# A change to a kernel

A Trainium2 kernel in Tile for eight cores. Each change is traced through the code before it is run; then its result is given, and at the end why.

## The inputs

From the reference program:

~~~python
D_MODEL = 1024
BATCH = 1
SEQ = 128
DEPTH = 2
DEC_BATCH = 1
DEC_SEQ = 1024
PAST_LEN = 256
GRID_W = 64
N_MIXERS = 2
N_HYENA = (DEPTH + 1) // 2
N_MLA = DEPTH // 2
EPS = 1e-6
HY_WIDTH = D_MODEL
SHORT_CONV = 3
FILTER_BANDS = 16
FILTER_EMB = 1 + 2 * FILTER_BANDS
FILTER_HIDDEN = 64
FAST_DECAY_PCT = 0.3
SLOW_DECAY_PCT = 1.5
DECAY_TARGET = 1e-2
N_HEADS = 16
Q_LORA = 384
KV_LORA = 256
QK_NOPE = 64
QK_ROPE = 32
V_HEAD = 64
ROPE_THETA = 10000.0
Q_BLOCK = 128
MLA_IN = Q_LORA + KV_LORA + QK_ROPE + N_HEADS * V_HEAD
kernel_name = 'hybrid_hyena_mla_diffusion_step'
_drawn_inputs = setup_float32
def setup_float32(seed: int = 0) -> dict:
    key = jax.random.key(0)
    ks = iter(jax.random.split(key, 40))
    f32 = jnp.float32
    def nrm(shape, s=1.0):
        return jax.random.normal(next(ks), shape, f32) * s
    D = D_MODEL
    return {
        'x_prompt': nrm((BATCH, SEQ, D)),
        'x_sample': nrm((DEC_BATCH, DEC_SEQ, D)),
        'cache_ckv': nrm((DEC_BATCH, N_MLA, PAST_LEN, KV_LORA)),
        'cache_kpe': nrm((DEC_BATCH, N_MLA, PAST_LEN, QK_ROPE)),
        'c': nrm((DEC_BATCH, D)),
        'c_ctx': nrm((D,)),
        'norm_w': 1.0 + nrm((DEPTH, D), 0.02),
        'ada_w': nrm((DEPTH, D, 3 * D), 0.5 * D ** -0.5),
        'ada_b': nrm((DEPTH, 3 * D), 0.02),
        'hy_w_in': nrm((N_HYENA, D, 4 * HY_WIDTH), D ** -0.5),
        'hy_conv_w': nrm((N_HYENA, SHORT_CONV, 3 * HY_WIDTH), 0.5),
        'hy_conv_b': nrm((N_HYENA, 3 * HY_WIDTH), 0.02),
        'hy_f_w1': nrm((N_HYENA, FILTER_EMB, FILTER_HIDDEN), FILTER_EMB ** -0.5),
        'hy_f_b1': nrm((N_HYENA, FILTER_HIDDEN), 0.02),
        'hy_f_freq': 1.0 + nrm((N_HYENA, FILTER_HIDDEN), 0.1),
        'hy_f_w2': nrm((N_HYENA, FILTER_HIDDEN, FILTER_HIDDEN), FILTER_HIDDEN ** -0.5),
        'hy_f_b2': nrm((N_HYENA, FILTER_HIDDEN), 0.02),
        'hy_f_w3': nrm((N_HYENA, FILTER_HIDDEN, 2 * HY_WIDTH), FILTER_HIDDEN ** -0.5),
        'hy_f_bias': nrm((N_HYENA, HY_WIDTH), 0.1),
        'hy_w_out': nrm((N_HYENA, HY_WIDTH, D), HY_WIDTH ** -0.5),
        'mla_w_in': nrm((N_MLA, D, MLA_IN), D ** -0.5),
        'mla_q_norm': 1.0 + nrm((N_MLA, Q_LORA), 0.02),
        'mla_w_qb': nrm((N_MLA, Q_LORA, N_HEADS * (QK_NOPE + QK_ROPE)), Q_LORA ** -0.5),
        'mla_kv_norm': 1.0 + nrm((N_MLA, KV_LORA), 0.02),
        'mla_w_kvb': nrm((N_MLA, KV_LORA, N_HEADS * (QK_NOPE + V_HEAD)), KV_LORA ** -0.5),
        'mla_w_o': nrm((N_MLA, N_HEADS * V_HEAD, D), (N_HEADS * V_HEAD) ** -0.5),
        'final_norm': 1.0 + nrm((D,), 0.02),
    }
def setup_float32(seed=0):
    import zlib
    import numpy as np
    out = dict(_drawn_inputs(seed))
    spreads = {}
    factors = {'cache_ckv': 8.0,
     'cache_kpe': 8.0,
     'norm_w': 2.977,
     'hy_conv_b': 8.0,
     'hy_f_b1': 8.0,
     'hy_f_freq': 8.0,
     'hy_f_b2': 8.0,
     'hy_f_bias': 3.347,
     'mla_q_norm': 8.0,
     'mla_kv_norm': 7.321,
     'final_norm': 7.588}
    for name, (base, spread) in spreads.items():
        noise = np.random.default_rng([zlib.crc32(name.encode()), seed]).standard_normal(out[name].shape)
        drawn = base * np.exp(spread * noise) if base else spread * noise
        out[name] = __import__('jax').numpy.asarray(drawn.astype(out[name].dtype))
    for name, factor in factors.items():
        out[name] = (out[name] * factor).astype(out[name].dtype)
    return out
def setup_inputs():
    return {k: jnp.asarray(v).astype(jnp.bfloat16) for k, v in setup_float32(0).items()}
~~~

## The kernel

This version passes the check below. Parts that the changes do not touch are left out, as marked.

~~~python
import math
import ml_dtypes
import numpy as np
import concourse.bass as bass
from concourse import mybir
from concourse.kernels.custom_comms.mesh import tile_mesh_allgather_device, tile_mesh_alltoall_device
AF = mybir.ActivationFunctionType
ALU = mybir.AluOpType
AX = mybir.AxisListType
BF = mybir.dt.bfloat16
H = mybir.dt.float16
F32 = mybir.dt.float32
G8 = [list(range(8))]
EPS = 1e-6
bf16 = ml_dtypes.bfloat16
def input_shard_spec():
    m = ("core_a", "core_b", "hbm")
    return {
        "ada_w": (None, None, m),
        "ada_b": (None, m),
        "hy_f_bias": (None, m),
        "mla_w_qb": (None, None, m),
        "mla_w_kvb": (None, None, m),
    }
def _consts():
    c = {}
    t = np.arange(512)
    m = np.arange(512)
    ke, ko = 2 * m, 2 * m + 1
    kse = np.where(m == 0, 1024, ke)
    ang = lambda tt, k: np.pi * np.outer(2 * tt + 1, k) / 2048.0
    TF = np.stack([np.cos(ang(t, ke)), np.sin(ang(t, kse)), np.cos(ang(t, ko)), np.sin(ang(t, ko))])
    wce = np.where(m == 0, 1.0, 2.0) / 2048.0
    wo = np.full(512, 2.0 / 2048.0)
    TI = np.stack([(TF[0] * wce).T, (TF[1] * wce).T, (TF[2] * wo).T, (TF[3] * wo).T])
    an2 = lambda k: np.pi * np.outer(t, k) / 1024.0
    TH = np.stack([np.cos(an2(ke)), np.sin(an2(ke)), np.cos(an2(ko)), np.sin(an2(ko))])
    lay = lambda T: np.ascontiguousarray(T.reshape(4, 4, 128, 512).transpose(2, 0, 1, 3)).astype(np.float16)
    c["TF"], c["TI"], c["TH"] = lay(TF / 16.0), lay(TI), lay(TH)
    t = np.arange(128)
    k = np.arange(128)
    ks = np.where(k == 0, 128, k)
    angp = lambda kk: np.pi * np.outer(2 * t + 1, kk) / 256.0
    wp = np.where(k == 0, 1.0, 2.0) / 256.0
    P = np.stack(
        [
            np.cos(angp(k)) / 16.0,
            np.sin(angp(ks)) / 16.0,
            (np.cos(angp(k)) * wp).T,
            (np.sin(angp(ks)) * wp).T,
            np.cos(np.pi * np.outer(t, k) / 128.0),
            np.sin(np.pi * np.outer(t, k) / 128.0),
            np.eye(128),
            np.ones((128, 128)),
        ]
    )
    c["PT"] = np.ascontiguousarray(P.transpose(1, 0, 2)).astype(np.float16)
    ex = np.zeros((128, 128))
    ex[:, 0] = (-1.0) ** t
    ex[0, :] = (-1.0) ** k
    P = np.concatenate([P, ex[None]])
    c["PT"] = np.ascontiguousarray(P.transpose(1, 0, 2)).astype(np.float16)
    c["IH"] = np.eye(128).astype(np.float16)
    c["IB"] = np.ascontiguousarray(P[6:8].transpose(1, 0, 2)).astype(bf16)
    def feats(L):
        f32 = np.float32
        tt = np.linspace(0.0, 1.0, L, dtype=f32)[:, None]
        w = (f32(2.0 * math.pi / L) * np.arange(L, dtype=f32))[:, None]
        bands = np.linspace(1e-4, 15, 16, dtype=f32)[None, :]
        z = np.concatenate([tt, np.cos(bands * w), -np.sin(bands * w)], axis=-1).astype(np.float32)
        return z.T
    z = np.concatenate([feats(1024), feats(128)], axis=1)
    z0 = z.astype(bf16)
    z1 = (z - z0.astype(np.float32)).astype(bf16)
    z2 = (z - z0.astype(np.float32) - z1.astype(np.float32)).astype(bf16)
    c["ZF"] = np.concatenate([z0, z1, z2], axis=0)
    mx = math.log(1e-2) / 0.3
    mn = math.log(1e-2) / 1.5
    d = np.abs(np.linspace(mn, mx, 1024, dtype=np.float32)).reshape(8, 128)
    tt = np.concatenate([np.linspace(0.0, 1.0, 1024, dtype=np.float32), np.linspace(0.0, 1.0, 128, dtype=np.float32)])
    c["DC"] = np.exp(-tt[None, None, :] * d[:, :, None]).astype(np.float16)
    inv = (10000.0 ** (-np.arange(0, 16, 2, dtype=np.float32) / 16.0)).astype(np.float32)
    tok = np.arange(1024)
    ar = (tok // 64)[:, None] * inv
    ac = (tok % 64)[:, None] * inv
    a32 = np.concatenate([ar, ar, ac, ac], axis=1).T
    cs = np.stack([np.cos(a32), np.sin(a32)]).astype(np.float32)
# ... lines 88 to 97 left out
def kernel(tc, ins, outs):
    nc = tc.nc
    V, S, T, P = nc.vector, nc.scalar, nc.tensor, nc.gpsimd
    C = {k: nc.inline_tensor(v, name="cst" + k) for k, v in _consts().items()}
    pid = nc.partition_id()
    c128 = bass.ds(pid * 128, 128)
    c16 = bass.ds(pid * 16, 16)
    c64a = bass.ds(pid * 64, 64)
    c64b = bass.ds(pid * 64 + 512, 64)
    with tc.sbuf_pool(name="main", bufs=1) as sb:
        def tl(shape, dt, name):
            return sb.tile(shape, dt, name=name)
        s1cm = tc.sbuf_pool(name="ph1", bufs=1)
        s1 = s1cm.__enter__()
        adaw = [s1.tile([128, 8, 384], BF, name="adaw%d" % l) for l in range(2)]
        small = tl([38, 128], BF, "small")
        small2 = tl([17, 128], BF, "small2")
        IB = tl([128, 2, 128], BF, "IB")
        PT = tl([128, 9, 128], H, "PT")
        IH = tl([128, 128], H, "IH")
        xrA = s1.tile([128, 4, 1024], BF, name="xrA", tag="xrA")
        xrB = s1.tile([128, 5, 1024], BF, name="xrB", tag="xrB")
        xr = lambda a: xrA[:, a, :] if a < 4 else xrB[:, a - 4, :]
        win = s1.tile([128, 8, 4, 128], BF, name="win")
        zf = s1.tile([99, 1152], BF, name="zf")
        fw1 = s1.tile([99, 64], BF, name="fw1")
        fw2 = s1.tile([64, 64], BF, name="fw2")
        fw3 = s1.tile([64, 2, 128], BF, name="fw3")
        fv3 = s1.tile([3, 64], BF, name="fv3")
        fb = s1.tile([1, 128], BF, name="fb")
        dec = s1.tile([128, 1152], H, name="dec")
        xoA = s1.tile([80, 1024], BF, name="xoA", tag="xoA")
        xoB = s1.tile([64, 1024], BF, name="xoB", tag="xoB")
# ... lines 131 to 134 left out
        ckp = tl([128, 2, 32], BF, "ckp")
        wout = tl([128, 8, 1024], BF, "wout")
        wmi = tl([128, 8, 672], BF, "wmi")
        def late_loads():
            nc.sync.dma_start(out=xoA[16:80, :], in_=ins["x_sample"][0][c64a, :])
            nc.sync.dma_start(out=xoA[0:16, :], in_=ins["x_prompt"][0][c16, :])
            nc.sync.dma_start(out=xoB[:], in_=ins["x_sample"][0][c64b, :])
            for t_ in range(2):
                nc.sync.dma_start(
                    out=coT[64 + 32 * t_ : 96 + 32 * t_], in_=C["CO"][bass.ds(pid, 1), :, t_, :].rearrange("a p t -> (a p) t")
                )
            nc.sync.dma_start(out=wqb[:], in_=ins["mla_w_qb"][0].rearrange("(k p) n -> p k n", p=128))
            nc.sync.dma_start(out=wkv[:], in_=ins["mla_w_kvb"][0].rearrange("(k p) n -> p k n", p=128))
            nc.sync.dma_start(out=cck[:], in_=ins["cache_ckv"][0, 0].rearrange("(a p) d -> p a d", p=128))
            nc.sync.dma_start(out=ckp[:], in_=ins["cache_kpe"][0, 0].rearrange("(a p) d -> p a d", p=128))
        def tab(nm):
            t_ = s1.tile([128, 4, 4, 512], H, name=nm, tag="tab", bufs=2)
            nc.sync.dma_start(out=t_[:], in_=C[nm][:])
            return t_
        E = mybir.EngineType
# ... lines 155 to 160 left out
        def xload(i):
            nc.sync.dma_start(
                out=(xrA, xrB)[i // 2][:, 2 * (i % 2) : 2 * (i % 2) + 2, :],
                in_=ins["x_sample"][0][256 * i : 256 * i + 256, :].rearrange("(a p) d -> p a d", p=128),
            )
# ... lines 166 to 186 left out
        A = tl([128, 2, 2, 8], F32, "A")
# ... lines 188 to 191 left out
        with tc.psum_pool(name="ps1", bufs=8) as ps:
            def pb(shape, dt, name):
                return ps.tile(shape, dt, name=name, tag="b")
# ... lines 195 to 201 left out
            def ada_mine(l):
                pa = pb([128, 3, 2], F32, "pa")
                for b in range(3):
                    for k in range(8):
                        T.matmul(
                            pa[:, b, :], lhsT=adaw[l][:, k, b * 128 : (b + 1) * 128], rhs=sc[:, k, :],
                            start=(k == 0), stop=(k == 7),
                        )
                am = tl([128, 3, 2], F32, "am%d" % l)
                ab = vecs[:, rows["ab"] + 3 * l : rows["ab"] + 3 * l + 3]
                V.tensor_tensor(out=am[:], in0=pa[:], in1=ab.unsqueeze(2).to_broadcast([128, 3, 2]), op=ALU.add)
                return am
            ag = [tl([128, 8, 6], F32, "ag%d" % l) for l in range(2)]
            def ada_gather(l, am):
                tile_mesh_allgather_device(
                    tc, ag[l][:], am[:].rearrange("p b c -> p (b c)"), "R p f -> S p R f", replica_groups=G8
                )
            def ada_mods(l):
                agv = ag[l][:].rearrange("p r (b c) -> p r b c", b=3)
                for cnd in range(2):
                    V.tensor_copy(
                        out=mods[:, l, cnd, :].rearrange("p (r b) -> p r b", b=3), in_=agv[:, :, :, cnd]
                    )
                    V.scalar_tensor_tensor(
                        out=A[:, l, cnd, :], in0=mods[:, l, cnd, 8:16], scalar=1.0,
                        in1=vecs[:, rows["nw"] + 8 * l : rows["nw"] + 8 * l + 8], op0=ALU.add, op1=ALU.mult,
                    )
# ... lines 229 to 231 left out
            hT = s1.tile([128, 8, 1152], H, name="hT", tag="hT")
            fv = tl([64, 8], F32, "fv")
            M = 12582912.0
            hd = s1.tile([64, 1152], F32, name="hd", tag="fA")
            nn = s1.tile([64, 1152], F32, name="nn", tag="fB")
            hq = s1.tile([64, 2, 1152], H, name="hq", tag="fC")
            h2 = s1.tile([64, 1152], H, name="h2")
            hh = s1.tile([128, 2, 1156], H, name="hh")
            hp = s1.tile([128, 2, 2, 512], H, name="hp")
            nrm = tl([128, 6], F32, "nrm")
            xh, pxs = {}, {}
            def sq(a):
                jk = s1.tile([128, 1024], BF, name="jk", bufs=1)
                S.activation(jk[:], xr(a), AF.Square, scale=1.0 / 32, accum_out=ss[:, a : a + 1])
                P.tensor_tensor(out=ss[:, a : a + 1], in0=ss[:, a : a + 1], in1=epsc[:], op=ALU.add)
                P.tensor_tensor(out=rr[:, a : a + 1], in0=ss[:, a : a + 1], in1=mhalf[:], op=ALU.pow)
            def nt(a):
                xh[a] = s1.tile([128, 1024], H, name="xh", bufs=2)
                V.tensor_scalar(xh[a][:], xr(a), rr[:, a : a + 1], None, op0=ALU.mult)
                pxs[a] = pb([128, 8, 128], H, "px")
                for k in range(8):
                    T.transpose(pxs[a][:, k, :], xh[a][:, k * 128 : (k + 1) * 128], ident)
            def ev(a):
                V.tensor_copy(out=hT[:, :, a * 128 : (a + 1) * 128], in_=pxs[a][:])
            pf = {}
            def L1mm(i):
                o, w = zc[i]
                pf[i] = pb([64, 512], F32, "pf")
                T.matmul(pf[i][:, 0:w], lhsT=fw1[:], rhs=zf[:, o : o + w], start=True, stop=True)
            def L2mm(i):
                o, w = zc[i]
                pf[i] = pb([64, 512], F32, "pf")
                T.matmul(pf[i][:, 0:w], lhsT=fw2[:], rhs=hq[:, 0, o : o + w], start=True, stop=False)
                T.matmul(pf[i][:, 0:w], lhsT=fw2[:], rhs=hq[:, 1, o : o + w], start=False, stop=True)
            def La(i, b):
                o, w = zc[i]
                S.activation(hd[:, o : o + w], pf[i][:, 0:w], AF.Identity, scale=fv[:, 3:4], bias=fv[:, b : b + 1])
            def Lv(i):
                o, w = zc[i]
                V.tensor_scalar(nn[:, o : o + w], hd[:, o : o + w], M, -M, op0=ALU.add, op1=ALU.add)
                V.tensor_tensor(out=hd[:, o : o + w], in0=hd[:, o : o + w], in1=nn[:, o : o + w], op=ALU.subtract)
            def L1s(i):
                o, w = zc[i]
                S.activation(nn[:, o : o + w], hd[:, o : o + w], AF.Sin, scale=6.283185)
                S.activation(hq[:, 0, o : o + w], hd[:, o : o + w], AF.Sin, scale=6.283185)
                V.tensor_tensor(
                    out=hq[:, 1, o : o + w], in0=nn[:, o : o + w], in1=hq[:, 0, o : o + w], op=ALU.subtract
                )
            def L2s(i):
                o, w = zc[i]
                S.activation(h2[:, o : o + w], hd[:, o : o + w], AF.Sin, scale=6.283185)
            def hhmm(h, i):
                o, w = zc[i]
                pf["h", h, i] = pb([128, 512], F32, "pf")
                T.matmul(pf["h", h, i][:, 0:w], lhsT=fw3[:, h, :], rhs=h2[:, o : o + w], start=True, stop=True)
            def hhv(h, i):
                o, w = zc[i]
                oo = o if o < 1024 else 1028
                V.tensor_tensor(out=hh[:, h, oo : oo + w], in0=pf["h", h, i][:, 0:w], in1=dec[:, o : o + w], op=ALU.mult)
            def habs(h):
                jk = s1.tile([128, 1024], BF, name="jk", bufs=1)
                S.activation(jk[:], hh[:, h, 0:1024], AF.Abs, accum_out=nrm[:, h : h + 1])
                jk = s1.tile([128, 1024], BF, name="jk", bufs=1)
                S.activation(jk[:, 0:128], hh[:, h, 1028:1156], AF.Abs, accum_out=nrm[:, 2 + h : 3 + h])
            def hfold(h):
                for j, op in enumerate((ALU.add, ALU.subtract)):
                    V.tensor_tensor(out=hp[:, j, h, :], in0=hh[:, h, 0:512], in1=hh[:, h, 1024:512:-1], op=op)
# ... lines 299 to 322 left out
            for b in (3, 0):
                nc.sync.dma_start(out=win[:, :, b, :], in_=wsrc[:, :, b, c128])
            nc.sync.dma_start(out=dec[:], in_=C["DC"][bass.ds(pid, 1)].rearrange("a p t -> (a p) t"))
            TH = tab("TH")
            nc.sync.dma_start(out=PT[:], in_=C["PT"][:])
            nc.sync.dma_start(out=fb[:], in_=ins["hy_f_bias"][:, :])
            nc.sync.dma_start(out=adaw[1][:], in_=ins["ada_w"][1].rearrange("(k p) n -> p k n", p=128))
            TF = tab("TF")
            late_loads()
            nc.sync.dma_start(out=wout[:], in_=ins["hy_w_out"][0].rearrange("(k p) n -> p k n", p=128))
            nc.sync.dma_start(out=wmi[:], in_=ins["mla_w_in"][0][:, 0:672].rearrange("(k p) n -> p k n", p=128))
            P.memset(hh[:, :, 1024:1028], 0.0)
            shb = tl([128, 8], H, "shb")
            wins = s1.tile([128, 8, 4, 128], H, name="wins")
            def mkwins(sl):
                for k in range(8):
                    V.tensor_scalar(wins[:, k, sl, :], win[:, k, sl, :], A[:, 0, 0, k : k + 1], None, op0=ALU.mult)
            bias = tl([128, 4], F32, "bias")
            def mkbias(bs):
                pbi = pb([128, 2], F32, "pbi")
                for i, b in enumerate(bs):
                    for k in range(8):
                        T.matmul(
                            pbi[:, i : i + 1], lhsT=win[:, k, b, :], rhs=shb[:, k : k + 1], start=(k == 0), stop=(k == 7)
                        )
                for i, b in enumerate(bs):
                    V.tensor_copy(out=bias[:, b : b + 1], in_=pbi[:, i : i + 1])
# ... lines 350 to 353 left out
            u = s1.tile([128, 3, 1156], H, name="u", tag="xrA")
            for c0, c1 in ((0, 1), (1025, 1027), (1155, 1156)):
                P.memset(u[:, :, c0:c1], 0.0)
            def pmm(b, i):
                o, w = zc[i]
                pf[b, i] = pb([128, 512], F32, "pf")
                for k in range(8):
                    T.matmul(
                        pf[b, i][:, 0:w], lhsT=(wins if o < 1024 else win)[:, k, b, :], rhs=hT[:, k, o : o + w],
                        start=(k == 0), stop=(k == 7),
                    )
            def pev(b, i):
                o, w = zc[i]
                kw = dict(bias=bias[:, b : b + 1]) if o < 1024 else {}
                if b == 3:
                    oo = o if o < 1024 else 1026
                    S.activation(sgt[:, oo : oo + w], pf[b, i][:, 0:w], AF.Silu, **kw)
                else:
                    d = u[:, b, (1 + o if o < 1024 else 1027) :][:, 0:w]
                    S.activation(d, pf[b, i][:, 0:w], AF.Identity, **kw)
            def conv(b, out, m):
                S.activation(out, u[:, b, 1:1155], AF.Identity, scale=vec("cw1", b), bias=vec("cb", b))
                for j in (0, 2):
                    V.scalar_tensor_tensor(
                        out=out, in0=u[:, b, j : j + 1154], scalar=vec("cw%d" % j, b), in1=out, op0=ALU.mult, op1=ALU.add
                    )
                if m is not None:
                    V.tensor_tensor(out=m, in0=m, in1=out, op=ALU.mult)
# ... lines 382 to 395 left out
            UC = s1.tile([128, 4496], H, name="UC", tag="xrB")
# ... lines 397 to 417 left out
            dg = s1.tile([128, 6, 128], H, name="dg")
# ... lines 419 to 427 left out
            TI = s1.tile([128, 4, 4, 512], H, name="TI", tag="hT")
            nc.sync.dma_start(out=TI[:], in_=C["TI"][:])
            ffT = s1.tile([128, 4, 4, 128], H, name="ffT")
# ... lines 431 to 441 left out
            fpT = s1.tile([128, 2, 128], H, name="fpT")
            p = pb([128, 2, 128], F32, "pf")
            e512 = s1.tile([1, 2, 128], H, name="e512")
# ... lines 445 to 455 left out
            HH = s1.tile([128, 2, 2, 4, 128], H, name="HH")
            HB = s1.tile([128, 2, 4, 128], H, name="HB")
            def spectrum(gs):
                for g, src, par, ri, edge in gs:
                    p = pb([128, 4, 128], F32, "pf")
                    for i in range(4):
                        for kt in range(4):
                            T.matmul(
                                p[:, i, :], lhsT=TH[:, g, kt, i * 128 : (i + 1) * 128], rhs=ffT[:, src, kt, :],
                                start=(kt == 0), stop=(kt == 3 and edge is None),
                            )
                        if edge is not None:
                            T.matmul(p[:, i, :], lhsT=sgn, rhs=e512[:, edge, :], start=False, stop=True)
                    S.copy(out=HH[:, par, ri], in_=p[:])
# ... lines 470 to 477 left out
            uvT = s1.tile([128, 2, 4, 128], H, name="uvT", tag="uvT")
# ... lines 479 to 483 left out
            zpT = s1.tile([128, 128], H, name="zpT")
# ... lines 485 to 487 left out
            Hp = s1.tile([128, 3, 128], H, name="Hp")
# ... lines 489 to 499 left out
            Zp = s1.tile([128, 2, 128], H, name="Zp")
            S.copy(out=Zp[:], in_=pz[:])
            Yp = s1.tile([128, 4, 128], H, name="Yp")
# ... lines 503 to 509 left out
            ZZ = s1.tile([128, 2, 2, 512], H, name="ZZ", tag="fA")
            YY = s1.tile([128, 2, 2, 4, 128], H, name="YY", tag="fB")
            m1 = s1.tile([128, 2, 512], H, name="m1", tag="xh", bufs=2)
            m2 = s1.tile([128, 2, 512], H, name="m2", tag="xh", bufs=2)
            def forward(g, src, par, ri):
                p = pb([128, 4, 128], F32, "pf")
                for i in range(4):
                    for kt in range(4):
                        T.matmul(
                            p[:, i, :], lhsT=TF[:, g, kt, i * 128 : (i + 1) * 128], rhs=uvT[:, src, kt, :],
                            start=(kt == 0), stop=(kt == 3),
                        )
                S.copy(out=ZZ[:, par, ri, :], in_=p[:].rearrange("p i c -> p (i c)"))
            def product(par):
                for ci, m_ in ((0, m1), (1, m2)):
                    h_ = HH[:, par] if (ci == 0 or par == 1) else HB[:]
                    V.tensor_tensor(
                        out=m_[:], in0=h_.rearrange("p r i c -> p r (i c)"),
                        in1=ZZ[:, par, ci, :].unsqueeze(1).to_broadcast([128, 2, 512]), op=ALU.mult,
                    )
                yv = YY[:, par].rearrange("p r i c -> p r (i c)")
                V.tensor_tensor(out=yv[:, 0, :], in0=m1[:, 0, :], in1=m2[:, 1, :], op=ALU.subtract)
                V.tensor_tensor(out=yv[:, 1, :], in0=m1[:, 1, :], in1=m2[:, 0, :], op=ALU.add)
# ... lines 533 to 536 left out
            T.matmul(pyp[:], lhsT=Yp[:, 1, :], rhs=PT[:, 3, :], start=False, stop=True)
            for src, n_, o in ((xoA, 80, 0), (xoB, 64, 80)):
                px = pb([128, 8, 80], BF, "px")
                for k in range(8):
                    T.transpose(px[:, k, 0:n_], src[:, k * 128 : (k + 1) * 128], identb[0:n_, 0:n_])
                pxs[o] = px
            V.tensor_tensor(
# ... lines 544 to 548 left out
            for j in range(2):
                for dst, (ri, g) in ((pQ, ((1, 1), (0, 2))[j]), (pP, ((0, 0), (1, 3))[j])):
                    for mt in range(4):
                        T.matmul(
                            dst[:], lhsT=YY[:, j, ri, mt, :], rhs=TI[:, g, mt, :],
                            start=(j == 0 and mt == 0), stop=(j == 1 and mt == 3),
                        )
            Qs = s1.tile([128, 512], F32, name="Qs", tag="fC")
            last_act = S.copy(out=Qs[:], in_=pQ[:])
            yy = s1.tile([128, 2, 512], H, name="yy", tag="uvT")
# ... lines 559 to 565 left out
            tile_mesh_alltoall_device(tc, rcv[:], snd[:], replica_groups=G8)
            for src, n_, o in ((xoA, 80, 0), (xoB, 64, 80)):
                V.tensor_copy(out=xoT[:, :, o : o + n_], in_=pxs[o][:, :, 0:n_])
            ada_mods(1)
            for i, (l, c0) in enumerate(((0, 16), (1, None), (1, 0), (1, 16))):
                for cnd, o, w in ((1, 0, 16), (0, 16, 128)):
                    src = A[:, 1, cnd, :] if c0 is None else mods[:, l, cnd, c0 : c0 + 8]
                    (S.copy if i in (2, 3) else V.tensor_copy)(
                        out=big[:, i, :, o : o + w], in_=src.unsqueeze(2).to_broadcast([128, 8, w])
                    )
        s1cm.__exit__(None, None, None)
        latecm = tc.sbuf_pool(name="late", bufs=1)
        late = latecm.__enter__()
        def tl2(shape, dt, name):
            return late.tile(shape, dt, name=name)
        wmg = late.tile([128, 8, 1024], BF, name="wmg", tag="wmg")
        csT = tl2([96, 2, 1024], F32, "csT")
        wo = tl2([128, 8, 1024], BF, "wo")
        fnb = tl2([128, 1024], BF, "fnb")
        for t_ in (csT[0:1, 0, 0:1], wmg[0:1, 0, 0:1]):
            V.tensor_copy(out=t_, in_=rcv[0:1, 0, 0:1])
        nc.sync.dma_start(out=csT[:], in_=C["CS"][:])
        nc.sync.dma_start(out=wmg[:], in_=ins["mla_w_in"][0][:, 672:1696].rearrange("(k p) n -> p k n", p=128))
        kvg = tl2([128, 8, 3, 144], H, "kvg")
        qg = tl2([128, 8, 3, 144], H, "qg")
        sg2 = tl2([128, 8, 144], H, "sg2")
        groups = ((0, 80), (80, 64))
        gb = tl2([80, 1024], H, "gb")
        gall = tl2([128, 1024], H, "gall")
        x1t = tl2([80, 1024], H, "x1t")
        K = tl2([128, 2, 1408], H, "K")
        Q = tl2([128, 2, 1152], H, "Q")
        VV = tl2([128, 11, 4, 64], H, "VV")
        cT = tl2([128, 2, 256], H, "cT")
        wkn = tl2([128, 2, 128], BF, "wkn")
        wqn = tl2([128, 3, 128], BF, "wqn")
        wqr = tl2([128, 2, 3, 96], BF, "wqr")
        wrk = tl2([128, 8, 64], BF, "wrk")
        kv4 = wmi[:, :, 640:672].rearrange("p k (g t e) -> p k g t e", g=2, t=2)
        wr4 = wrk[:, :, 32:64].rearrange("p k (g t e) -> p k g t e", g=2, t=2)
        P.tensor_copy(out=wrk[:, :, 0:32], in_=wmi[:, :, 640:672])
# ... lines 607 to 610 left out
        f3 = lambda t_: t_[:].rearrange("p r s t -> p r (s t)")
        cccm = tc.collective(replica_groups=G8, shared_outs=[f3(kvg), f3(qg)], sems=2)
        cc = cccm.__enter__()
        P.memset(VV[:, :, 1:3, :], 1.0)
        P.memset(K[32:64, 1, :], 0.0)
# ... lines 616 to 624 left out
        P.tensor_copy(out=wqn[:].rearrange("p k (h c) -> p k h c", h=2), in_=wq4[:, :, :, 0:64])
# ... lines 626 to 641 left out
        BUFS = {"s": 3, "x": 3, "v": 2}
        def pb(shape, dt, name, tag="s"):
            return ps.tile(shape, dt, name=name, tag=tag, bufs=BUFS[tag])
# ... lines 645 to 650 left out
        for a in range(2):
            T.transpose(p[64:96, a * 128 : (a + 1) * 128], ckp[:, a, :], identb)
        V.tensor_copy(out=K[64:96, 0, 1024:1280], in_=p[64:96, :])
        V.tensor_copy(out=K[0:32, 1, 1024:1280], in_=p[64:96, :])
        xa = s2.tile([128, 8, 144], H, name="xa")
        sq = s2.tile([128, 8, 144], BF, name="sq")
        pss = pb([128, 144], F32, "pss", "v")
        def ssum(mp):
            for k in (2 * mp, 2 * mp + 1):
                T.matmul(pss[:], lhsT=ones, rhs=sq[:, k, :], start=(k == 0), stop=(k == 7))
        for mp in range(4):
            p = pb([128, 2, 144], F32, "po", "x")
            ms = slice(2 * mp, 2 * mp + 2)
            for i in range(2):
                for k in range(8):
                    T.matmul(
                        p[:, i, :], lhsT=wout[:, k, (2 * mp + i) * 128 : (2 * mp + i + 1) * 128], rhs=rcv[:, k, :],
                        start=(k == 0), stop=(k == 7),
                    )
            if mp:
                ssum(mp - 1)
            xg = s2.tile([128, 2, 144], H, name="xg", bufs=2)
            V.tensor_tensor(out=xg[:], in0=p[:], in1=big[:, 0, ms, :], op=ALU.mult)
            V.tensor_tensor(out=x1T[:, ms, :], in0=xg[:], in1=xoT[:, ms, :], op=ALU.add)
            S.activation(sq[:, ms, :], x1T[:, ms, :], AF.Square)
            V.tensor_tensor(out=xa[:, ms, :], in0=x1T[:, ms, :], in1=big[:, 1, ms, :], op=ALU.mult)
        ssum(3)
        def rstd(out, p, n):
            S.activation(out, p, AF.Ln, scale=1.0 / n, bias=epsc[:])
            S.activation(out, out, AF.Exp, scale=-0.5)
        r1 = s2.tile([128, 144], F32, name="r1")
        r1b = s2.tile([128, 144], H, name="r1b")
        S.activation(r1[:], pss[:], AF.Ln, scale=1.0 / 1024, bias=epsc[:])
        S.activation(r1b[:], r1[:], AF.Exp, scale=-0.5)
        h2h = [s2.tile([128, 4, 144], H, name="h2%d" % hf) for hf in range(2)]
        for hf in range(2):
            ms = slice(4 * hf, 4 * hf + 4)
            V.tensor_tensor(
                out=h2h[hf][:], in0=xa[:, ms, :], in1=r1b[:].unsqueeze(1).to_broadcast([128, 4, 144]), op=ALU.mult
            )
            V.tensor_tensor(out=h2h[hf][:], in0=h2h[hf][:], in1=big[:, 2, ms, :], op=ALU.add)
        minek = s2.tile([128, 3, 144], H, name="minek")
        P.memset(minek[:, 2, :], 0.0)
        mineq = s2.tile([128, 3, 144], H, name="mineq")
        def mm(p, w):
            for k in range(8):
                T.matmul(p, lhsT=w(k), rhs=h2h[k // 4][:, k % 4, :], start=(k == 0), stop=(k == 7))
        if True:
            lat, rl = {}, {}
            def lat_mm(key, c0, nt, tag):
                lat[key] = pb([128, nt, 144], F32, "po", tag)
                for i in range(nt):
                    mm(lat[key][:, i, :], lambda k: wmi[:, k, c0 + i * 128 : c0 + (i + 1) * 128])
                sq_ = s2.tile([128, nt, 144], BF, name="sq" + key)
                S.activation(sq_[:], lat[key][:], AF.Square)
                return sq_
            def lat_norm(key, sq_, nt, out):
                pr = pb([128, 144], F32, "po", "v")
                for i in range(nt):
                    T.matmul(pr[:], lhsT=ones, rhs=sq_[:, i, :], start=(i == 0), stop=(i == nt - 1))
                r = s2.tile([128, 144], F32, name="r" + key)
                rstd(r[:], pr[:], 128 * nt)
                for i in range(nt):
                    V.scalar_tensor_tensor(
                        out=out[:, i, :], in0=lat[key][:, i, :], scalar=vec(key, i), in1=r[:], op0=ALU.mult, op1=ALU.mult
                    )
            sqq = lat_mm("qn", 0, 3, "s")
            sqk = lat_mm("kn", 384, 2, "x")
            lat_norm("qn", sqq, 3, mineq)
            n1 = cc.remote_dma_broadcast_einops(f3(qg), f2(mineq), remote_sem=cc.sems[1], repeat="R p f -> S p R f")
            p = pb([128, 144], F32, "po", "x")
            mm(p[64:128, :], lambda k: wrk[:, k, :])
            lat_norm("kn", sqk, 2, minek)
            k1 = s2.tile([128, 144], F32, name="k1")
            V.tensor_tensor(out=k1[64:128], in0=p[64:128], in1=coT[64:128], op=ALU.mult)
            V.tensor_copy(out=minek[64:96, 2, :], in_=k1[96:128])
            V.tensor_tensor(out=minek[64:96, 2, :], in0=k1[64:96], in1=minek[64:96, 2, :], op=ALU.add)
            n0 = cc.remote_dma_broadcast_einops(f3(kvg), f2(minek), remote_sem=cc.sems[0], repeat="R p f -> S p R f")
            cc.wait_inc(cc.sems[1], n1, acquire=[f3(qg)])
            cc.wait_inc(cc.sems[0], n0, acquire=[f3(kvg)])
        cccm.__exit__(None, None, None)
        for t_ in (wo[0:1, 0, 0:1], fnb[0:1, 0:1]):
            V.tensor_copy(out=t_, in_=minek[0:1, 1, 0:1])
        nc.sync.dma_start(out=wo[:], in_=ins["mla_w_o"][0].rearrange("(k p) n -> p k n", p=128))
        nc.sync.dma_start(out=fnb[:], in_=ins["final_norm"][:].partition_broadcast(128))
        gg = s2.tile([128, 8, 144], F32, name="gg")
        tg = s2.tile([128, 8, 144], F32, name="tg")
        def gate(mp):
            p = pb([128, 2, 144], F32, "po", "x")
            for i in range(2):
                m = 2 * mp + i
                mm(p[:, i, :], lambda k: wmg[:, k, m * 128 : (m + 1) * 128])
            S.copy(out=gg[:, 2 * mp : 2 * mp + 2, :], in_=p[:])
        def gate_max():
            P.tensor_scalar(tg[:], gg[:], -80.0, None, op0=ALU.max)
        def gate_fin():
            S.activation(tg[:], tg[:], AF.Exp, scale=-1.0)
            S.activation(tg[:], tg[:], AF.Ln, bias=1.0)
            S.activation(tg[:], tg[:], AF.Exp, scale=-1.0)
            P.tensor_tensor(out=sg2[:], in0=tg[:], in1=gg[:], op=ALU.mult)
        def grow(dst, o, w, h):
            p = pb([128, 4, 128], F32, "po", "s")
            for j in range(4):
                T.matmul(p[0:w, j, :], lhsT=big[:, 3, 4 * h + j, o : o + w], rhs=ident, start=True, stop=True)
            S.copy(out=dst[:, h * 512 : (h + 1) * 512], in_=p[0:w].rearrange("p j c -> p (j c)"))
        def xrow():
            p = pb([128, 8, 128], H, "po", "s")
            for k in range(8):
                T.transpose(p[0:80, k, :], x1T[:, k, 0:80], ident)
            S.copy(out=x1t[:], in_=p[0:80].rearrange("p k c -> p (k c)"))
        wog = late.tile([128, 8, 1024], H, name="wog", tag="wmg")
        def fold(*ks):
            for k in ks:
                P.tensor_tensor(out=wog[:, k, :], in0=wo[:, k, :], in1=gall[:], op=ALU.mult)
        o2 = [tl2([128, 8, w], H, "o2%d" % i) for i, (o, w) in enumerate(groups)]
        s3 = late
        stg = s3.tile([128, 3, 128], H, name="stg")
        def ksl(slot, o, w):
            if o < 1024:
                return kvg[:, o // 128 : (o + w) // 128, slot, 16:144]
            if o < 1280:
                return cT[:, slot, o - 1024 : o - 1024 + w]
            return stg[:, slot, o - 1280 : o - 1280 + w]
        def kexp(parts, tag):
            p = pb([128, 512], F32, "pt", tag)
            o0 = parts[0][0]
            w0 = sum(w for _, w in parts)
            for o, w in parts:
                for k in range(2):
                    T.matmul(
                        p[:, o - o0 : o - o0 + w], lhsT=wkn[:, k, :], rhs=ksl(k, o, w), start=(k == 0), stop=(k == 1)
                    )
            return p, o0, w0
        def kput(pk, h, eng):
            p, o0, w0 = pk
            r = slice(64 * h, 64 * h + 64)
            if eng is S:
                S.copy(out=K[r, h, o0 : o0 + w0], in_=p[r, 0:w0])
            else:
                V.tensor_copy(out=K[r, h, o0 : o0 + w0], in_=p[r, 0:w0])
        def krope(h):
            p0 = 64 - 64 * h
            V.tensor_copy(
                out=K[p0 : p0 + 32, h, 0:1024].rearrange("p (r t) -> p r t", r=8), in_=kvg[64:96, :, 2, 16:144]
            )
            V.tensor_copy(out=K[p0 : p0 + 32, h, 1280:1408], in_=stg[64:96, 2, :])
        qt1 = s2.tile([96, 2, 512], H, name="qt1")
        qsl = {0: (16, 64), 512: (80, 64), 1024: (0, 16)}
        def qexp(o, w):
            c0, cw = qsl[o]
            p = pb([128, 512], F32, "pt", "x")
            for k in range(3):
                T.matmul(p[:, 0:w], lhsT=wqn[:, k, :], rhs=qg[:, :, k, c0 : c0 + cw], start=(k == 0), stop=(k == 2))
            S.copy(out=Q[0:64, 0, o : o + w], in_=p[0:64, 0:w])
            S.copy(out=Q[64:128, 1, o : o + w], in_=p[64:128, 0:w])
        def qrope(o, w):
            c0, cw = qsl[o]
            for j in range(2 if o < 1024 else 1):
                p = pb([96, 512], F32, "pt", "s")
                for k in range(3):
                    T.matmul(
                        p[:, 0:w], lhsT=wqr[:, j, k, :], rhs=qg[:, :, k, c0 : c0 + cw], start=(k == 0), stop=(k == 2)
                    )
# ... lines 814 to 825 left out
        def vexp(k0):
            kts = list(range(k0, min(k0 + 4, 11)))
            p = pb([128, 4, 2, 64], F32, "pt", "s")
            for i, kt in enumerate(kts):
                for k in range(2):
                    T.matmul(
                        p[:, i], lhsT=ksl(k, kt * 128, 128), rhs=wvv[:, k, :, 64:128], start=(k == 0), stop=(k == 1)
                    )
            S.copy(out=VV[:, k0 : k0 + len(kts), 0:4:3, :], in_=p[:, 0 : len(kts)])
        scale = 1.0 / math.sqrt(96.0)
        mx = s3.tile([128, 3, 18], F32, name="mx")
        nm = s3.tile([128, 18], H, name="nm")
        KQ = [(0, 97, 96), (0, 128, 32)]
        def rowmax_steps(h, qts):
            steps = []
            lo, hi = (0, 96) if h == 0 else (0, 128)
            i0 = h * 9 + qts[0]
            n_ = len(qts)
            if qts[0] == 8:
                def go():
                    p = pb([128, 128], F32, "pc")
                    T.matmul(p[:], lhsT=Q[lo:hi, h, 1024:1152], rhs=K[lo:hi, h, 1280:1408], start=True, stop=True)
                    V.tensor_reduce(mx[:, 0, i0 : i0 + 1], p[:], AX.X, ALU.max)
# ... lines 849 to 852 left out
                        def go(qt=qt, i=h * 9 + qt, half=half):
                            p = pb([128, 512], F32, "ps")
                            T.matmul(
                                p[:], lhsT=Q[lo:hi, h, qt * 128 : (qt + 1) * 128],
                                rhs=K[lo:hi, h, 512 * half : 512 * half + 512], start=True, stop=True,
                            )
                            V.tensor_reduce(mx[:, half, i : i + 1], p[:], AX.X, ALU.max)
                        steps.append(go)
                    if j % 2 == 1:
                        def go2(qt=qt, i=h * 9 + qt):
                            p = pb([128, 2, 256], F32, "pc")
                            for jj in range(2):
                                q_ = qt - 1 + jj
                                T.matmul(
                                    p[:, jj, :], lhsT=Q[lo:hi, h, q_ * 128 : (q_ + 1) * 128],
                                    rhs=K[lo:hi, h, 1024:1280], start=True, stop=True,
                                )
                            V.tensor_reduce(mx[:, 2, i - 1 : i + 1], p[:], AX.X, ALU.max)
                        steps.append(go2)
            def put_a():
                if qts[0] != 8:
                    for a in (1, 2):
                        V.tensor_tensor(
                            out=mx[:, 0, i0 : i0 + n_], in0=mx[:, 0, i0 : i0 + n_], in1=mx[:, a, i0 : i0 + n_], op=ALU.max
                        )
                V.tensor_scalar(nm[:, i0 : i0 + n_], mx[:, 0, i0 : i0 + n_], -1.0 / 16, None, op0=ALU.mult)
            def put_b():
                p = pb([128, 512], H, "pc")
                r = KQ[h][2]
                for j in range(n_):
                    T.transpose(p[r : r + 1, j * 128 : (j + 1) * 128], nm[:, i0 + j : i0 + j + 1], ident)
                V.tensor_copy(
                    out=Q[r : r + 1, h, qts[0] * 128 : qts[0] * 128 + 128 * n_], in_=p[r : r + 1, 0 : 128 * n_]
                )
            return steps + [put_a, put_b]
        pend = []
        def pv_step():
# ... lines 890 to 898 left out
            if j == len(kts) - 1:
                n0, d0 = (0, 64) if h == 0 else (64, 0)
                den = s3.tile([128, 512], F32, name="den", tag="den", bufs=2)
                S.activation(den[n0 : n0 + 64, 0:qw], po[d0 : d0 + 64, 0:qw], AF.Ln)
                S.activation(den[n0 : n0 + 64, 0:qw], den[n0 : n0 + 64, 0:qw], AF.Exp, scale=-1.0)
                if q0 == 1024:
                    dst = o2[0][:, :, 0:16]
                elif q0 < 512:
                    dst = o2[0][:, q0 // 64 : (q0 + qw) // 64, 16:80]
                else:
                    dst = o2[1][:, (q0 - 512) // 64 : (q0 - 512 + qw) // 64, :]
                nr = qw // dst.shape[2]
                V.tensor_tensor(
                    out=dst[n0 : n0 + 64], in0=po[n0 : n0 + 64, 0:qw].rearrange("p (r t) -> p r t", r=nr),
                    in1=den[n0 : n0 + 64, 0:qw].rearrange("p (r t) -> p r t", r=nr), op=ALU.mult,
                )
        def attend(h, q0, qw, kts, side, burst=0):
            lo, hi, _ = KQ[h]
            blk = dict(h=h, q0=q0, qw=qw, kts=kts)
            for j, kt in enumerate(kts):
                p = pb([128, 512], F32, "px", "x")
                T.matmul(
                    p[:, 0:qw], lhsT=K[lo:hi, h, kt * 128 : (kt + 1) * 128], rhs=Q[lo:hi, h, q0 : q0 + qw],
                    start=True, stop=True,
                )
                e = s3.tile([128, 512], H, name="e", tag="e", bufs=4)
                S.activation(e[:, 0:qw], p[:, 0:qw], AF.Exp, scale=scale)
                pend.append((blk, j, e))
                if len(pend) > 2:
                    pv_step()
                for _ in range(2 if j < burst else 1):
                    if side:
                        side.pop(0)()
            while side:
                side.pop(0)()
        def drain():
            while pend:
                pv_step()
        V.tensor_copy(
            out=stg[:].rearrange("p j (r t) -> p j r t", r=8), in_=kvg[:, :, :, 0:16].rearrange("p r j t -> p j r t")
        )
        krope(0)
        qexp(0, 512), qrope(0, 512)
        pk = [kexp(((0, 512),), "x"), kexp(((512, 512),), "x"), kexp(((1024, 256), (1280, 128)), "x")]
        kput(pk[0], 0, S), kput(pk[1], 0, V), kput(pk[2], 0, S)
        kput(pk[0], 1, S), kput(pk[1], 1, S), kput(pk[2], 1, S)
        blocks = [(0, [0, 1]), (0, [2, 3]), (1, [0, 1, 2, 3]), (0, [4, 5, 6, 7]), (1, [4, 5, 6, 7])]
        stp = [rowmax_steps(h, q) for h, q in blocks]
        fill = [
            lambda: vexp(0), lambda: gate(0), lambda: vexp(4), lambda: vexp(8), lambda: qexp(1024, 128),
            lambda: gate(1), lambda: qrope(1024, 128), lambda: gate(2),
        ]
        for st in stp[0]:
            st()
            if fill:
                fill.pop(0)()
        while fill:
            fill.pop(0)()
        KT = list(range(10))
        att = lambda i, side, burst=0: attend(
            blocks[i][0], blocks[i][1][0] * 128, 128 * len(blocks[i][1]), KT, side, burst
        )
        pr_ = [rowmax_steps(h, [8]) for h in range(2)]
        att(
            0,
            [stp[1][0], lambda: krope(1)] + stp[1][1:5] + [lambda: gate(3), gate_max, stp[1][5], lambda: grow(gall, 16, 128, 0)]
            + pr_[0][:2] + [stp[1][6], lambda: grow(gall, 16, 128, 1)], 6,
        )
        att(
            1,
            stp[2][:4] + [pr_[0][2], lambda: fold(0, 1)] + stp[2][4:8] + pr_[1][:2] + stp[2][8:11] + [pr_[1][2], stp[2][11]],
            6,
        )
        attend(0, 1024, 128, [10], [])
        attend(1, 1024, 128, [10], [])
        att(
            2,
            [lambda: qexp(512, 512), lambda: qrope(512, 512), lambda: fold(2, 3, 4, 5, 6, 7), gate_fin] + stp[3], 7,
        )
        r2 = [s3.tile([128, 8, w], H, name="r2%d" % gi) for gi, (o, w) in enumerate(groups)]
        og = [s3.tile([128, 8, w], H, name="og%d" % gi) for gi, (o, w) in enumerate(groups)]
        ya = [wout[0:80], s3.tile([64, 8, 1024], BF, name="ya1")[:]]
        yb = [s3.tile([w, 1024], BF, name="y%d" % gi) for gi, (o, w) in enumerate(groups)]
        jk = s3.tile([80, 1024], BF, name="jk")
        x2 = s3.tile([80, 1024], F32, name="x2")
        sts = [s3.tile([w, 2], F32, name="sts%d" % gi) for gi, (o, w) in enumerate(groups)]
        a2a = "R P S F -> S P R F"
        with tc.collective(
            replica_groups=G8, shared_outs=[r2[0][:], r2[1][:], ya[0], ya[1]], sems=5
        ) as cc:
            def send(gi):
                n = cc.remote_dma_broadcast_einops(r2[gi][:], o2[gi][:], remote_sem=cc.sems[gi], rearrange=a2a)
                cc.wait_inc(cc.sems[gi], n, acquire=[r2[gi][:]])
            def ogate(gi):
                o, w = groups[gi]
                V.tensor_tensor(out=og[gi][:], in0=r2[gi][:], in1=sg2[:, :, o : o + w], op=ALU.mult)
            def rms(gi, parts):
                w = groups[gi][1]
                t_ = sts[gi]
                for src, c_, a_ in parts:
                    S.activation(jk[0:w, c_], src, AF.Square, scale=1.0 / 32, accum_out=t_[:, a_ : a_ + 1])
                if len(parts) == 2:
                    V.tensor_tensor(out=t_[:, 0:1], in0=t_[:, 0:1], in1=t_[:, 1:2], op=ALU.add)
                S.activation(t_[:, 0:1], t_[:, 0:1], AF.Ln, bias=epsc[0:w])
                S.activation(t_[:, 1:2], t_[:, 0:1], AF.Exp, scale=-0.5)
            w0 = groups[0][1]
            pw = {}
            def t0_half(n_, ks):
                c_ = slice(n_ * 512, (n_ + 1) * 512)
                if ks[0] == 0:
                    pw[n_] = pb([w0, 512], F32, "pw")
                for k in ks:
                    T.matmul(pw[n_][:], lhsT=og[0][:, k, :], rhs=wo[:, k, c_], start=(k == 0), stop=(k == 7))
                if ks[-1] == 7:
                    V.tensor_tensor(out=x2[:, c_], in0=pw[n_][:], in1=gb[:, c_], op=ALU.mult)
                    V.tensor_tensor(out=x2[:, c_], in0=x2[:, c_], in1=x1t[:, c_], op=ALU.add)
            def states():
                for d, (slot, cw) in enumerate(((0, 128), (1, 128), (2, 32))):
                    p0 = 64 if slot == 2 else 0
                    p = pb([128, 128], H, "pt")
                    T.transpose(p[:, 0:cw], stg[p0 : p0 + cw, slot, :], ident[p0 : p0 + cw, p0 : p0 + cw])
                    sto = s3.tile([128, 128], BF, name="sto%d" % d)
                    V.tensor_copy(out=sto[:, 0:cw], in_=p[:, 0:cw])
                    if slot < 2:
                        nc.sync.dma_start(out=outs[2][0, 0][:, slot * 128 : (slot + 1) * 128], in_=sto[:])
                    else:
                        nc.sync.dma_start(out=outs[3][0, 0], in_=sto[:, 0:32])
            att(3, stp[4][:4] + [lambda: send(0)] + stp[4][4:] + [lambda: grow(gb, 0, 80, 0), lambda: grow(gb, 0, 80, 1), xrow], 4)
            ogate(0)
            def t0_norm():
                rms(0, [(x2[:], slice(0, 1024), 0)])
                V.scalar_tensor_tensor(
                    out=yb[0][:], in0=x2[:], scalar=sts[0][:, 1:2], in1=fnb[0:w0, :], op0=ALU.mult, op1=ALU.mult
                )
            att(
                4, [lambda n_=n_, ks=ks: t0_half(n_, ks) for n_ in range(2) for ks in ((0, 1, 2, 3), (4, 5, 6, 7))]
                + [states], 0,
            )
            p1 = [pb([64, 512], F32, "pw") for n_ in range(2)]
            for k in range(8):
                T.matmul(
                    p1[k // 4][:, (k % 4) * 128 : (k % 4 + 1) * 128], lhsT=x1T[:, k, 80:144], rhs=ident,
                    start=(k % 4 == 0), stop=False,
                )
            drain()
            send(1)
            t0_norm()
            n2 = cc.remote_dma_broadcast_einops(ya[0], yb[0][:], remote_sem=cc.sems[2], repeat="R p f -> S p R f")
            cc.wait_inc(cc.sems[2], n2, acquire=[ya[0]])
            ogate(1)
            for n_ in range(2):
                for k in range(8):
                    T.matmul(
                        p1[n_][:], lhsT=og[1][:, k, :], rhs=wog[:, k, n_ * 512 : n_ * 512 + 512],
                        start=False, stop=(k == 7),
                    )
            nc.sync.dma_start(out=outs[1][0][0:512, :].rearrange("(r p) d -> p r d", r=8), in_=ya[0][16:80])
            nc.sync.dma_start(out=outs[0][0].rearrange("(r p) d -> p r d", r=8), in_=ya[0][0:16])
            pf1 = s3.tile([64, 1024], H, name="pf1")
            for n_ in range(2):
                c_ = slice(512 * n_, 512 * n_ + 512)
                V.tensor_tensor(out=pf1[:, c_], in0=p1[n_][:], in1=fnb[0:64, c_], op=ALU.mult)
            rms(1, [(p1[n_][:], slice(512 * n_, 512 * n_ + 512), n_) for n_ in range(2)])
            for n_ in range(2):
                c_ = slice(512 * n_, 512 * n_ + 512)
                V.tensor_scalar(yb[1][:, c_], pf1[:, c_], sts[1][:, 1:2], None, op0=ALU.mult)
                n3 = cc.remote_dma_broadcast_einops(
                    ya[1][:, :, c_], yb[1][:, c_], remote_sem=cc.sems[3 + n_], repeat="R p f -> S p R f"
                )
            for n_ in range(2):
                c_ = slice(512 * n_, 512 * n_ + 512)
                cc.wait_inc(cc.sems[3 + n_], n3, acquire=[ya[1][:, :, c_]])
                nc.sync.dma_start(
                    out=outs[1][0][512:1024, c_].rearrange("(r p) d -> p r d", r=8), in_=ya[1][:, :, c_]
                )
        pscm.__exit__(None, None, None)
        s2cm.__exit__(None, None, None)
        latecm.__exit__(None, None, None)
        man.__exit__(None, None, None)
~~~

## The check

Each version is built for the chip and then run in the instruction-level simulator with its race detector on. The run must end, and the outputs must be finite and agree with the reference within bounds. A version can fail by a data race, a semaphore race, a deadlock, NaN or inf, wrong values, a read of memory that it has not written, or a refusal by the build. The simulator fills memory that was never written with NaN and refuses most reads of bytes that still belong to an earlier tile. Tile gives a tile its slot at its first write; tiles of one tag take their slots in the order in which the code first writes them, while other ready work may be reordered; a deadlock over slots is found when the kernel is built. The race detector takes semaphore waits and drains, with what follows from them, as order. Queue order serves between TensorE's matmuls and transposes, except in the row-tile case below; on another engine it does not order a compute instruction's write after an earlier compute instruction's read, whatever the distance. It also counts as data races, when nothing orders them, two engines on one PSUM bank and 32-partition quadrant, reads included; two matmuls from different row tiles of one tiling mode into one bank and quadrant; and two Pool instructions in which different Q7 cores both read or both write the same 16 partitions, the cores being counted from each operand's start partition. A wait on an engine's compute instruction covers its earlier compute instructions. Most reads of SBUF or PSUM bytes last written under another tensor's name are refused, padding included.

## Change 1, to the kernel above

~~~diff
--- before.py
+++ after.py
@@ -3,6 +3,8 @@
 import numpy as np
 import concourse.bass as bass
 from concourse import mybir
+from concourse.kernels.custom_comms.operand import get_peer_info
+from concourse.libnrt import PhysicalAddress, logical_to_physical_core_id
 from concourse.kernels.custom_comms.mesh import tile_mesh_allgather_device, tile_mesh_alltoall_device
 AF = mybir.ActivationFunctionType
 ALU = mybir.AluOpType
@@ -989,6 +991,23 @@
             def send(gi):
                 n = cc.remote_dma_broadcast_einops(r2[gi][:], o2[gi][:], remote_sem=cc.sems[gi], rearrange=a2a)
                 cc.wait_inc(cc.sems[gi], n, acquire=[r2[gi][:]])
+            def to_first(slot, dst, src):
+                for arm in tc.SwitchCoreId([E.Pool], n=256):
+                    rank = arm.logical % 8
+                    first = arm.logical - rank
+                    pas = [
+                        PhysicalAddress.from_phys(
+                            logical_to_physical_core_id(first + r, arm.node_id_4, trn_type="TRN2"), node_id=arm.node_id_4
+                        )
+                        for r in range(8)
+                    ]
+                    masks = [get_peer_info(pa, pas[0]).peer_dma_mask for pa in pas]
+                    cc.remote_dma(
+                        dst[:, rank], src, remote_sem=cc.sems[slot], pid=pas[0].pnc, routing_id=pas[0].rid,
+                        dma_engine_mask=masks[rank],
+                    )
+                    if rank == 0:
+                        cc.wait_inc(cc.sems[slot], sum(m.bit_count() for m in masks), acquire=[dst])
             def ogate(gi):
                 o, w = groups[gi]
                 V.tensor_tensor(out=og[gi][:], in0=r2[gi][:], in1=sg2[:, :, o : o + w], op=ALU.mult)
@@ -1043,8 +1062,7 @@
             drain()
             send(1)
             t0_norm()
-            n2 = cc.remote_dma_broadcast_einops(ya[0], yb[0][:], remote_sem=cc.sems[2], repeat="R p f -> S p R f")
-            cc.wait_inc(cc.sems[2], n2, acquire=[ya[0]])
+            to_first(2, ya[0], yb[0][:])
             ogate(1)
             for n_ in range(2):
                 for k in range(8):
@@ -1062,12 +1080,9 @@
             for n_ in range(2):
                 c_ = slice(512 * n_, 512 * n_ + 512)
                 V.tensor_scalar(yb[1][:, c_], pf1[:, c_], sts[1][:, 1:2], None, op0=ALU.mult)
-                n3 = cc.remote_dma_broadcast_einops(
-                    ya[1][:, :, c_], yb[1][:, c_], remote_sem=cc.sems[3 + n_], repeat="R p f -> S p R f"
-                )
+                to_first(3 + n_, ya[1][:, :, c_], yb[1][:, c_])
             for n_ in range(2):
                 c_ = slice(512 * n_, 512 * n_ + 512)
-                cc.wait_inc(cc.sems[3 + n_], n3, acquire=[ya[1][:, :, c_]])
                 nc.sync.dma_start(
                     out=outs[1][0][512:1024, c_].rearrange("(r p) d -> p r d", r=8), in_=ya[1][:, :, c_]
                 )
~~~

### Trace

1. The diff, in order.
   - Imports: `get_peer_info`, `PhysicalAddress`, `logical_to_physical_core_id`.
   - New `to_first(slot, dst, src)`: a Pool core switch. Each arm sends `src` into `dst[:, rank]` on the first core of the group, raising `cc.sems[slot]`. Only the rank 0 arm waits and acquires `dst`.
   - `ya[0]`: the broadcast and wait on `cc.sems[2]` become `to_first(2, ya[0], yb[0][:])`.
   - `ya[1]`: the two half broadcasts on `cc.sems[3]` and `cc.sems[4]` become `to_first(3 + n_, ...)`. The unconditional `cc.wait_inc(cc.sems[3 + n_], n3, ...)` goes away. The output DMAs stay.

2. Names. `E = mybir.EngineType` is bound earlier in `kernel`, so `E.Pool` resolves. `cc` is the inner collective with `sems=5`, so slots 2, 3 and 4 exist, and `send` uses 0 and 1. No slot is shared by two streams.

3. Shapes. `ya[0]` is `wout[0:80]`, [80, 8, 1024], so `ya[0][:, rank]` is [80, 1024], the shape of `yb[0]`. For `c_ = 0:512`, `ya[1][:, :, c_][:, rank]` is [64, 512], matching `yb[1][:, c_]`; the second half, 512:1024, does too. Both sides are bf16 SBUF. Ranks 0, 3 and 7 land in columns 0, 3 and 7, so the eight senders write disjoint bytes of the first core.

4. Semaphore count. Can core 0's wait pass early? Its arm waits for the sum of `bit_count()` over eight masks, and each sender is given `masks[rank]`. The Trainium skill's DMA page says participating engines each post a +1 after their data. If the remote form counts one per engine in the mask, the sum is met exactly when all eight transfers have landed. The helper's body is not printed, so this agreement is a consistent reading rather than a proof. One semaphore takes several DMAs, but the wait is for their full total, so partial completions of a later transfer cannot fill it: slots 3 and 4 are distinct.

5. Deadlock. Core 0 sends its own part before waiting on slot 2, and then does the same for 3 and 4. Cores 1 to 7 only send and go on. Cores 1 to 7 wait for none of slots 2, 3 and 4 inside an arm, so core 0's waits on those slots are fed by cores that these waits never hold. No cycle appears.

6. Can a peer's write hit `wout` on core 0 while core 0 still reads it? `wout` is last read as `lhsT=wout[...]` in the `mp` loop, long before `tc.collective(... shared_outs=[..., ya[0], ya[1]])` is entered. Moreover, each core reaches `to_first(2, ...)` only after `send(1)`, whose wait needs data from every peer, core 0 included. Core 0's `o2[1]` depends on attention results downstream of those matmuls. That closes the overwrite question.

7. Core 0's reads. `acquire=[dst]` stands in the rank 0 arm, and the Tile switch is scheduled as one unit, so the sync queue's `in_=ya[0][16:80]` and `in_=ya[1][:, :, c_]` follow the Pool wait. On core 0 all eight columns are written under the right tensors.

8. The same two reads on a middle core, rank 3. Who writes `ya[0]` there? Nobody: its own send targets `pas[0].pnc`, and no peer targets it. `ya[0]` is a view of `wout`, which was loaded by `nc.sync.dma_start(out=wout[:], ...)`. The DMA `out=outs[1][0][0:512, :]` therefore reads bytes written under `wout`'s own name: legal, finite, but weights instead of results. `outs[0]` gets weights likewise.

9. Rank 3, `ya[1]`. This is `s3.tile([64, 8, 1024], BF, name="ya1")` with `s3 = late`, 16384 bytes per partition. Its only writers were the removed broadcasts, which ran from every core to every core. Now the remote DMA addresses core 0 alone. So on ranks 1 to 7 no byte of `ya1` is ever written. Yet `nc.sync.dma_start(out=outs[1][0][512:1024, c_]..., in_=ya[1][:, :, c_])` lies outside any arm and runs on all eight cores, once per `c_`.

10. What do those bytes hold? Is some earlier line an initialiser? The `late` pool opens after `s1cm.__exit__`, so it may lie over `ph1` tiles such as `xrA`, `win` or `tab`. No memset or copy touches `ya1`. If over `ph1`, the bytes were last written under another tensor's name; if not, they are NaN. Either way the read on ranks 1 to 7 is of memory that the version has not written. The build need not notice, since the rank 0 arm carries an acquire of `dst` at trace time.

11. Could the check look at core 0 only? Then outputs would agree, provided that the simulator lets the other cores' stale DMA run. The check refuses most reads of bytes that still belong to an earlier tile, and nothing printed exempts cores 1 to 7. Which cores' outputs are compared is not printed, and that leaves a real chance of passing.

12. Remaining places. `to_first(3, ...)` makes core 0 wait before half 1 is scaled on its Pool-dependent path; that costs time, not order. `yb[1]` halves are disjoint, so the second `V.tensor_scalar` does not overwrite a source in flight. `states()` and its outputs are untouched.

13. Weighing. Two faults remain on ranks 1 to 7: wrong rows from `wout` (finite, seen only if those outputs are compared) and the read of never-written `ya1`, which occurs on every schedule and is refused during the run, before outputs are compared. The latter ranks first. The forecast is a refused read of `ya1` on a core other than the first; a pass would need the check to ignore those cores entirely.

Verdict before the run: it reads memory that it has not written, or goes out of bounds (chance of passing: 36 in 100).

### Result

The version read memory that it had not written, or went out of bounds.

~~~text
concourse.bass_interp.WorkerFailure: Worker process crashed during simulation: 2 (exit code 1), 3 (exit code 1), 4 (exit code 1), 5 (exit code 1), 6 (exit code 1), 7 (exit code 1), 8 (exit code 1)
Worker 2 raised RuntimeError: Attempt to read data for sbuf tensor ya1_1889 (id: 190) accessed memory that's potentially conflicting with
- TH_238 (line 153, id: 58)
- TF_243 (line 153, id: 59)
(The other workers' errors are in this exception's `raised`, and on stderr.)
~~~

## Trying a fix

Steps 9 and 10 hold: workers 2 to 8 are ranks 1 to 7, whose `ya1_1889` (id 190) no send fills; its bytes still belong to `TH_238` and `TF_243`, the `tab` tiles. A local write before the collective opens must precede the unconditional output DMAs.

~~~diff
--- before.py
+++ after.py
@@ -985,4 +985,5 @@
         x2 = s3.tile([80, 1024], F32, name="x2")
         sts = [s3.tile([w, 2], F32, name="sts%d" % gi) for gi, (o, w) in enumerate(groups)]
+        P.memset(ya[1], 0.0)
         a2a = "R P S F -> S P R F"
         with tc.collective(
~~~

Every core now owns all of `ya1` before its DMAs read it, and the space total is unchanged. `ya[0]` was already written as `wout`. The new risk is the memset against peers' writes on the first core; being traced before `shared_outs` is announced, it should precede the ready signals. Cores 1 to 7 still output zeros and weights, so a comparison of every core's outputs would fail. A first-core comparison should pass. Chance of passing: 69 in 100.

The patched version passed the check.

The run confirms that the patch lifts the refusal and that the memset brings no reported race; the patched version was not run on a chip. It only quiets the check: cores 1 to 7 still store `wout` weights in `outs[0]` and in the first half of `outs[1]`, and now zeros in the second half of `outs[1]`. "must precede" is too strong: putting the output DMAs of both `ya[0]` and `ya[1]` into a rank 0 arm that their issuing engine takes too (the printed switch names only `E.Pool`) would also remove these reads; this was not run.

## Why change 1 failed

The deciding rule comes from the check: most reads of bytes that still belong to an earlier tile are refused, and these output DMAs' reads were. Before the change, the `repeat="R p f -> S p R f"` broadcasts filled the tile on all eight cores, so every output DMA read bytes that had arrived. `cc.wait_inc` cannot replace them: it only declares a count and writes no byte.

On a chip (not run) the stale read raises nothing that a skill page names. It would only put table bytes into output copies that the repaired version also fills with useless data, so likely only the checker objects.

The trace in hindsight. The forecast before the run was right, by the right cause: step 9, with step 10 naming `tab` among the possible earlier owners.

False: step 6, "reaches `to_first(2, ...)` only after `send(1)`, whose wait needs data from every peer"; this `wait_inc` holds no engine, and later accesses of the acquired buffer wait for the count. The order comes from `yb[0]`, which depends through `x2` and `og[0]` on `r2[0]`, sent by all cores. Step 7, "follow the Pool wait"; no Pool wait exists, the output DMAs themselves wait for the count. Step 12, "makes core 0 wait before half 1 is scaled"; it does not. Step 5 errs in the same way with "before waiting on slot 2": core 0 does not stop in the arm, though the conclusion that no cycle appears stands. Steps 1 and 4 also speak of a wait made by the arm, where the arm only declares a count. On cores 1 to 7 the join after the switch pads the semaphore up to the rank 0 arm's count, so their output DMAs go ahead and make the refused read instead of hanging.

Step 4 rested on an unprinted helper, and step 10's remark on the build was a guess. Step 11's doubt is settled in two parts: the seven cores that make the stale read crash, so the check does not ignore their reads, while the pass shows that useless rows stored by them do not fail the comparison.

To carry over. When an all-core broadcast is narrowed to one receiver, list every read of the destination that still runs on the other cores, and find who writes those bytes there; a declared semaphore count writes none.
